# A change to a kernel

A Trainium2 kernel in raw Bass. Each change is traced through the code before it is run; then its result is given, and at the end why.

## The inputs

From the reference program:

~~~python
D_MODEL = 2048
BATCH = 1
SEQ = 256
DEPTH = 2
HEAD_DIM = 128
ATTN_HEADS = 12
ATTN_WIDTH = ATTN_HEADS * HEAD_DIM
DILATION_PATTERNS = ((128, 1), (512, 4), (2048, 16))
ATTN_BLOCK = 128
CONV_WIDTH = 1536
CONV_KERNEL = 3
RET_HEADS = 12
RET_HEAD_DIM = 128
RET_WIDTH = RET_HEADS * RET_HEAD_DIM
RET_CHUNK = 128
ROPE_BASE = 10000.0
NORM_EPS = 1e-6
IN_WIDTHS = (ATTN_WIDTH, ATTN_WIDTH, ATTN_WIDTH, ATTN_WIDTH,
             CONV_WIDTH, CONV_WIDTH, CONV_WIDTH, CONV_WIDTH,
             RET_WIDTH, RET_WIDTH, RET_WIDTH, RET_WIDTH,
             D_MODEL, D_MODEL, D_MODEL)
N_IN = sum(IN_WIDTHS)
kernel_name = "hybrid_dilated_conv_retention_gated_merge"
_drawn_inputs = setup_inputs
def setup_inputs(seed: int = 0) -> dict:
    key = jax.random.key(seed)
    ks = jax.random.split(key, 11)
    f32 = jnp.float32
    x = jax.random.normal(ks[0], (BATCH, SEQ, D_MODEL), f32)
    pre_norm_g = 1.0 + 0.1 * jax.random.normal(ks[1], (DEPTH, D_MODEL), f32)
    post_norm_g = 1.0 + 0.1 * jax.random.normal(ks[2], (DEPTH, D_MODEL), f32)
    w_in = jax.random.normal(ks[3], (DEPTH, D_MODEL, N_IN), f32) * (D_MODEL ** -0.5)
    conv_w = jax.random.normal(ks[4], (DEPTH, CONV_KERNEL, CONV_WIDTH), f32) * (CONV_KERNEL ** -0.5)
    conv_b = 0.02 * jax.random.normal(ks[5], (DEPTH, CONV_WIDTH), f32)
    w_branch_a = jax.random.normal(ks[6], (DEPTH, ATTN_WIDTH, D_MODEL), f32) * (ATTN_WIDTH ** -0.5)
    w_branch_c = jax.random.normal(ks[7], (DEPTH, CONV_WIDTH, D_MODEL), f32) * (CONV_WIDTH ** -0.5)
    w_branch_r = jax.random.normal(ks[8], (DEPTH, RET_WIDTH, D_MODEL), f32) * (RET_WIDTH ** -0.5)
    w_out = jax.random.normal(ks[9], (DEPTH, D_MODEL, D_MODEL), f32) * (D_MODEL ** -0.5)
    return {"x": x, "pre_norm_g": pre_norm_g, "post_norm_g": post_norm_g, "w_in": w_in,
            "conv_w": conv_w, "conv_b": conv_b, "w_branch_a": w_branch_a,
            "w_branch_c": w_branch_c, "w_branch_r": w_branch_r, "w_out": w_out}
def setup_inputs(seed=0):
    import zlib
    import numpy as np
    out = dict(_drawn_inputs(seed))
    spreads = {}
    factors = {'conv_b': 3.398}
    for name, (base, spread) in spreads.items():
        noise = np.random.default_rng([zlib.crc32(name.encode()), seed]).standard_normal(out[name].shape)
        drawn = base * np.exp(spread * noise) if base else spread * noise
        out[name] = __import__('jax').numpy.asarray(drawn.astype(out[name].dtype))
    for name, factor in factors.items():
        out[name] = (out[name] * factor).astype(out[name].dtype)
    return out
~~~

## The kernel

This version passes the check below. Parts that the changes do not touch are left out, as marked.

~~~python
import math
from contextlib import ExitStack
import numpy as np
import concourse.bass as bass
from concourse import mybir
F32 = mybir.dt.float32
F32R = mybir.dt.float32r
ALU = mybir.AluOpType
ACT = mybir.ActivationFunctionType
AX_X = mybir.AxisListType.X
P = 128
DEPTH = 2
D_MODEL = 2048
SEQ = 256
TILES = SEQ // P
WIDTH = 1536
HEADS = WIDTH // P
DILATIONS = ((128, 1), (512, 4), (2048, 16))
ROPE_BASE = 10000.0
EPS = 1e-6
COLS = 512
HPB = COLS // P
GROUPS = WIDTH // COLS
OUT_BLOCKS = D_MODEL // COLS
KT = D_MODEL // P
KT_MIX = WIDTH // P
CHUNK = 4
HALF = 2
RAW_SLOTS = 4
SPLIT_SLOTS = 4
SIDE_BANKS = 4
MIXERS = ("attention", "conv", "retention")
SECTION = {"attention": {"q": 0, "k": 1, "v": 2, "z": 3},
           "conv": {"u": 4, "b": 5, "c": 6, "z": 7},
           "retention": {"q": 8, "k": 9, "v": 10, "z": 11}}
ROLES = {"attention": "vqkz", "conv": "ucbz", "retention": "vqkz"}
GATES_AT = 12 * GROUPS
STEPS = {"attention": TILES + TILES + HPB + HPB + HPB // 2 + TILES,
         "conv": TILES + TILES,
         "retention": TILES + TILES + HPB + HPB // 2 + TILES}
X_STEPS = TILES * KT // HPB
MERGE_STEPS = TILES * OUT_BLOCKS
CONST_PARTS = (("ident", P), ("log_count", 3 * P), ("causal", 3 * P), ("cos", TILES * 64),
               ("sin", TILES * 64), ("neg_sin", TILES * 64), ("gamma_q", TILES * HEADS),
               ("gamma_v", TILES * HEADS))
CONST_AT, CONST_COLS = {}, 0
# ... lines 47 to 49 left out
PARAM_COLS = KT + 4 * KT_MIX
# ... lines 51 to 64 left out
BLOCKS = layer_blocks()
NBLOCKS = len(BLOCKS)
FIRST_HALF = [0]
for _b in BLOCKS:
    FIRST_HALF.append(FIRST_HALF[-1] + _b[2] // HALF)
HALVES = FIRST_HALF[-1]
CHUNKS = HALVES * HALF // CHUNK
BLOCK_OF = [n for n, _b in enumerate(BLOCKS) for _ in range(_b[2] // HALF)]
PER_BLOCK_GROUP = len(ROLES["attention"])
MIXER_BLOCKS = PER_BLOCK_GROUP * GROUPS + 2 * OUT_BLOCKS
AHEAD = SPLIT_SLOTS
def split_before(j):
    return [0] if j == 0 else [2 * j - 1, 2 * j]
X_HALVES = 2 * OUT_BLOCKS - 1
XT_PARTS = ((0, 2), (2, 4), (4, 8), (8, 12), (12, 16))
def first_block(mixer, g):
    return MIXER_BLOCKS * MIXERS.index(mixer) + PER_BLOCK_GROUP * g
def step0(mixer, g):
    before = X_STEPS
    for m in MIXERS[:MIXERS.index(mixer)]:
        before += GROUPS * STEPS[m]
    return before + g * STEPS[mixer]
MERGE_STEP0 = step0("retention", GROUPS)
SIDE_STEPS = MERGE_STEP0 + MERGE_STEPS
assert NBLOCKS % 2 == 0 and SIDE_STEPS % SIDE_BANKS == 0
assert HALVES % SPLIT_SLOTS == 0 and CHUNKS % RAW_SLOTS == 0
B = KT // HALF
def due(table, offset=0):
    out = {}
    for mixer, whats in table.items():
        for g in range(GROUPS):
            for what, at in whats:
                out.setdefault(FIRST_HALF[first_block(mixer, g)] + at + offset, []).append((what, mixer, g))
    return out
PE_DUE = due({
# ... lines 100 to 104 left out
ACT_DUE = due({
# ... lines 106 to 109 left out
DVE_DUE = due({
    "attention": [("scores", 3 * B + 4), ("sums", 4 * B + 1), ("values", 4 * B + 4), ("out", 4 * B + 6)],
    "conv": [("conv0", 2 * B + 3), ("conv1", 2 * B + 4), ("conv2", 2 * B + 5), ("gate", 4 * B),
             ("out", 4 * B + 2)],
    "retention": [("scores", 3 * B + 5), ("values", 4 * B + 1), ("norm", 4 * B + 2),
                  ("gate", 4 * B + 3), ("out", 4 * B + 6)]}, AHEAD)
EVICT_DUE = {FIRST_HALF[n + 1] - 1 + AHEAD: n for n in range(NBLOCKS)}
SQUARES_FROM = B
EVICT_DUE[SQUARES_FROM + OUT_BLOCKS + 2] = EVICT_DUE.pop(FIRST_HALF[1] - 1 + AHEAD)
MERGE_BLOCK0 = first_block("retention", GROUPS) + OUT_BLOCKS
MERGE_DUE = {FIRST_HALF[MERGE_BLOCK0 + j + 1] + 2: j for j in range(OUT_BLOCKS)}
MERGE_DRAIN_DUE = {h + AHEAD: j for h, j in MERGE_DUE.items()}
RESIDUAL_DUE = FIRST_HALF[MERGE_BLOCK0 + OUT_BLOCKS] + AHEAD + 1
def build(nc, x, xT, w_in, w_attention, w_conv, w_retention, w_out, post_g, params, consts, out):
# ... lines 124 to 131 left out
    out_rows = out.rearrange("(t p) d -> p t d", p=P)
    with ExitStack() as ctx:
        def sb(name, shape, dt=F32):
            return ctx.enter_context(nc.sbuf_tensor(name, shape, dt))
        def sem(name):
            return ctx.enter_context(nc.semaphore(name))
# ... lines 138 to 144 left out
        merged = sb("merged", [P, TILES, D_MODEL])
        gates = sb("gates", [P, TILES, D_MODEL])
        post_gain = sb("post_gain", [P, D_MODEL])
# ... lines 148 to 150 left out
        z_sb = sb("z_sb", [P, TILES, COLS])
# ... lines 152 to 155 left out
        probsT = sb("probsT", [P, HPB, 3 * P])
        par_all = sb("par_all", [P, DEPTH * PARAM_COLS])
        cst = sb("cst", [P, CONST_COLS])
        stat = sb("stat", [P, 72])
        exponent = sb("exponent", [P, 8])
        ps = [ctx.enter_context(nc.psum_tensor(f"ps{i}", [P, COLS], F32)) for i in range(8)]
        def const(name):
            a, b = CONST_AT[name]
            return cst[:, a:b]
# ... lines 165 to 169 left out
        def pre_gain(l, k):
            return par_all[:, l * PARAM_COLS + k:l * PARAM_COLS + k + 1]
        def tap(l, i, ch):
            at = l * PARAM_COLS + KT + i * KT_MIX + ch
            return par_all[:, at:at + 1]
        def conv_bias(l, ch):
            return tap(l, 3, ch)
        x_ssq, x_sum, x_rstd = stat[:, 56:64], stat[:, 0:2], stat[:, 2:4]
        y_ssq, y_sum, y_rstd = stat[:, 4:12], stat[:, 12:14], stat[:, 14:16]
        neg_max, row_sum, row_inv = stat[:, 16:24], stat[:, 24:32], stat[:, 32:40]
        o_ssq, o_rstd = stat[:, 40:48], stat[:, 48:56]
        work = probs[:, :, :].rearrange("p h c -> p (h c)")
# ... lines 182 to 186 left out
        half_done = sem("half_done")
        evicted = [sem(f"evicted{i}") for i in range(2)]
# ... lines 189 to 198 left out
        residual_in = [sem(f"residual_in{j}") for j in range(OUT_BLOCKS)]
        zeroed = sem("zeroed")
        post_gain_in = sem("post_gain_in")
        x_new = sem("x_new")
        x_squared = sem("x_squared")
        x_sum_ready = sem("x_sum_ready")
        x_mean = sem("x_mean")
# ... lines 206 to 222 left out
        merged_ready = sem("merged_ready")
        y_squared = sem("y_squared")
        y_sum_ready = sem("y_sum_ready")
        y_mean = sem("y_mean")
        y_rstd_ready = sem("y_rstd_ready")
        residual_out = sem("residual_out")
        output_out = sem("output_out")
        sp_passed = sem("sp_passed")
        pool_passed = sem("pool_passed")
        def chunk_landed(l, i):
            return raw_in[i % RAW_SLOTS], l * (16 * CHUNKS // RAW_SLOTS) + 16 * (i // RAW_SLOTS + 1)
        def done_half(l, h):
            return half_done, l * HALVES + (SPLIT_SLOTS + h + 1)
        def done_block(l, n):
            return done_half(l, FIRST_HALF[n + 1] - 1)
        def moved_out(l, n):
            return evicted[n % 2], l * (TILES * NBLOCKS // 2) + TILES * (n // 2 + 2)
        def bank_free(l, n):
            return evicted[n % 2], l * (TILES * NBLOCKS // 2) + TILES * (n // 2 + 1)
        def step_no(l, m):
            return l * SIDE_STEPS + m - X_STEPS
        def step_ready(l, m):
            return side_ready, step_no(l, m) + 1
        def step_drained(l, m):
            return drained[m % SIDE_BANKS], step_no(l, m) // SIDE_BANKS + 2
        def side_bank_free(l, m):
            return drained[m % SIDE_BANKS], step_no(l, m) // SIDE_BANKS + 1
        def x_added(l, m):
            return x_new, (l - 1) * X_STEPS + m
        def count(semaphore, per_layer):
            return lambda l, n: (semaphore, l * per_layer + n)
        group_no = {(m, g): GROUPS * i + g for i, m in enumerate(MIXERS) for g in range(GROUPS)}
# ... lines 255 to 258 left out
        def lead_no(mixer, g, t):
            return TILES * group_no[mixer, g] + t + 1
        def merge_lead_no(j, t):
            return TILES * 3 * GROUPS + TILES * j + t + 1
        def bank(n, t):
            return ps[2 * (n % 2) + t]
        def side(m):
            return ps[4 + m % SIDE_BANKS]
        def tok(t):
            return slice(t * P, (t + 1) * P)
        def head(h):
            return slice(h * P, (h + 1) * P)
        def heads4(ap):
            return ap.rearrange("p (h c) -> p h c", h=HPB)
        block = ctx.enter_context(nc.Block())
        @block.sync
        def _(sp):
            def xT_load(part):
                a, b = XT_PARTS[part]
                sp.dma_start(xT_sb[:, a:b, :], xT[:, a:b, :]).then_inc(xT_in[part], 16)
            def raw_load(l, name, tiles, col, c, a, b, i, done):
                sp.dma_start(
                    raw[:, i % RAW_SLOTS, a * COLS:b * COLS].rearrange("p (k n) -> p k n", k=b - a),
                    weights[name][:, l * tiles + c * CHUNK + a:l * tiles + c * CHUNK + b, col:col + COLS],
                ).then_inc(done, 16)
            for l in range(DEPTH):
                for n, (name, col, tiles, _what) in enumerate(BLOCKS):
                    for c in range(tiles // CHUNK):
                        i = FIRST_HALF[n] * HALF // CHUNK + c
                        if l == 0 and i == 0:
                            raw_load(l, name, tiles, col, c, 0, HALF, i, first_in)
                            xT_load(1)
                            raw_load(l, name, tiles, col, c, HALF, CHUNK, i, raw_in[0])
                            xT_load(2)
                            continue
                        sp.wait_ge(trail_ready, l * HALVES + (2 * i + 2))
                        sp.sem_inc(sp_passed, 1)
                        raw_load(l, name, tiles, col, c, 0, CHUNK, i, raw_in[i % RAW_SLOTS])
                        if l == 0 and i + 2 < len(XT_PARTS):
                            xT_load(i + 2)
                        elif l == 0 and i + 1 == RAW_SLOTS:
                            for j in range(OUT_BLOCKS):
                                cols = slice(COLS * j, COLS * (j + 1))
                                sp.dma_start(gates[:, :, cols], x_rows[:, :, cols]).then_inc(residual_in[j], 16)
            for j in range(OUT_BLOCKS):
                cols = slice(COLS * j, COLS * (j + 1))
                sp.wait_ge(*x_added(DEPTH, TILES * (j + 1)))
                sp.dma_start(out_rows[:, :, cols], gates[:, :, cols]).then_inc(output_out, 16)
            sp.wait_ge(output_out, 16 * OUT_BLOCKS)
        @block.gpsimd
        def _(pool):
            def wait(semaphore, value):
                pool.wait_ge(semaphore, value)
                pool.sem_inc(pool_passed, 1)
            def rstd(src, mean_sem, mean_value, dst, width, n):
                pool.tensor_scalar(dst, src, 1.0 / width, EPS, ALU.mult, ALU.add).then_inc(mean_sem, 1)
                pool.wait_ge(mean_sem, mean_value)
                return pool.tensor_tensor(dst, dst, exponent[:, 0:n], ALU.pow)
            pool.memset(exponent[:, :], -0.5).then_inc(zeroed, 1)
            pool.memset(prodT[:, :, 0:2], 0.0).then_inc(zeroed, 1)
            pool.wait_ge(zeroed, 2)
            pool.wait_ge(half_done, SPLIT_SLOTS + 2)
            pool.dma_start(cst[:, :], consts).then_inc(tables_in, 16)
            for l in range(DEPTH):
                for j in range(OUT_BLOCKS if l else 0):
                    cols = slice(COLS * j, COLS * (j + 1))
                    wait(*x_added(l, TILES * (j + 1)))
                    pool.dma_start(out_rows[:, :, cols], gates[:, :, cols]).then_inc(residual_out, 16)
                wait(x_sum_ready, l + 1)
                rstd(x_sum, x_mean, l + 1, x_rstd, D_MODEL, 2).then_inc(x_rstd_ready, 1)
                pool.dma_start(post_gain[:, :], post_g[l:l + 1, :].to_broadcast((P, D_MODEL))).then_inc(post_gain_in, 16)
                for g in range(GROUPS):
                    wait(o_ssq_ready, l * GROUPS + (g + 1))
                    rstd(o_ssq, o_mean, l * GROUPS + (g + 1), o_rstd, P, 8).then_inc(o_rstd_ready, 1)
                wait(y_sum_ready, l + 1)
                rstd(y_sum, y_mean, l + 1, y_rstd, D_MODEL, 2).then_inc(y_rstd_ready, 1)
            pool.wait_ge(residual_out, 16 * OUT_BLOCKS * (DEPTH - 1))
        @block.tensor
        def _(pe):
            def transposes(l, m, sources):
                pe.wait_ge(*side_bank_free(l, m))
                for i, s in enumerate(sources):
                    last = pe.transpose(side(m)[:, head(i)], s, ident)
                last.then_inc(side_ready, 1)
# ... lines 343 to 405 left out
                        pe.wait_ge(ret_gated, l * GROUPS + (g + 1))
                    for t in range(TILES):
                        transposes(l, s0 + t, [z_sb[:, t, head(h)] for h in range(HPB)])
            def wait_stationary(l, n, k):
                kind, mixer, _role, j = BLOCKS[n][3]
                if n == 0 and l == 0:
                    pe.wait_ge(xT_trail, k + 1)
                elif n == 0 and k % HPB == 0:
                    for t in range(TILES):
                        pe.wait_ge(*step_drained(l, TILES * (k // HPB) + t))
                elif kind == "branch" and j == 0 and k == 0:
                    if mixer == "conv":
                        pe.wait_ge(conv_trail, l * (TILES * GROUPS) + TILES * GROUPS)
                    else:
                        s = step0(mixer, GROUPS - 1) + STEPS[mixer] - TILES
                        for t in range(TILES):
                            pe.wait_ge(*step_drained(l, s + t))
                elif kind == "out" and j == 0 and k % HPB == 0:
                    for t in range(TILES):
                        pe.wait_ge(*step_drained(l, MERGE_STEP0 + TILES * (k // HPB) + t))
            def multiply(l, h):
                n = BLOCK_OF[h]
                kind = BLOCKS[n][3][0]
                lead, trail = (oT_lead, oT_trail) if kind == "branch" else (hT_lead, hT_trail)
                slot = h % SPLIT_SLOTS
                k0 = HALF * (h - FIRST_HALF[n])
                wait_stationary(l, n, k0)
                if k0 == 0:
                    pe.wait_ge(*bank_free(l, n))
                if l == 0 and h == 0:
                    pe.wait_ge(first_trail, 1)
                else:
                    pe.wait_ge(trail_ready, l * HALVES + (2 * RAW_SLOTS + h + 1))
                for i in range(HALF):
                    if l == 0 and n == 0 and i > 0:
                        wait_stationary(l, n, k0 + i)
                        pe.wait_ge(trail_ready, 2 * RAW_SLOTS + h + 1)
                    if l > 0 and i == 1 and h % 2 == 0 and h // 2 + 1 < OUT_BLOCKS:
                        x_steps(l, TILES * (h // 2 + 1), TILES * (h // 2 + 2))
                    k = k0 + i
                    wl = w_lead[:, slot, i * COLS:(i + 1) * COLS]
                    wt = w_trail[:, slot, i * COLS:(i + 1) * COLS]
                    for t in range(TILES):
                        acc = bank(n, t)[:, :]
                        pe.matmul(acc, lead[:, k, tok(t)], wl, start=(k == 0), stop=False)
                        pe.matmul(acc, lead[:, k, tok(t)], wt, start=False, stop=False)
                        last = pe.matmul(acc, trail[:, k, tok(t)], wl, start=False,
                                         stop=(k == BLOCKS[n][2] - 1))
                last.then_inc(half_done, 1)
            def x_steps(l, first, last):
                for m in range(first, last):
                    j, t = divmod(m, TILES)
                    pe.wait_ge(*x_added(l, m + 1))
                    transposes(l, m, [gates[:, t, head(HPB * j + i)] for i in range(HPB)])
            for l in range(DEPTH):
                if l > 0:
                    x_steps(l, 0, TILES)
                for h in range(HALVES):
                    multiply(l, h)
                    for what, mixer, g in PE_DUE.get(h, []):
                        side_steps(l, what, mixer, g)
# ... lines 467 to 469 left out
                        for t in range(TILES):
                            transposes(l, MERGE_STEP0 + TILES * j + t,
                                       [merged[:, t, head(HPB * j + i)] for i in range(HPB)])
        @block.scalar
        def _(act):
            def split_lead(l, h):
                i = h * HALF // CHUNK
                part = (h * HALF % CHUNK) * COLS
                if part == 0 or (l == 0 and h == 1):
                    act.wait_ge(*chunk_landed(l, i))
                act.wait_ge(half_done, l * HALVES + (h + 1))
                act.activation(w_lead[:, h % SPLIT_SLOTS, :], raw[:, i % RAW_SLOTS, part:part + HALF * COLS],
                               ACT.Copy).then_inc(lead_ready, 1)
            def evict(l, n):
# ... lines 484 to 507 left out
                elif kind == "out":
                    act.wait_ge(*done_block(l, n))
                    for t in range(TILES):
                        act.activation(z_sb[:, t, :], bank(n, t)[:, :], ACT.Square,
                                       accum_out=y_ssq[:, OUT_BLOCKS * t + j:OUT_BLOCKS * t + j + 1]).then_inc(y_squared, 1)
            def lead_of_step(l, s, dst):
                act.wait_ge(*step_ready(l, s))
                act.activation(dst, heads4(side(s)[:, :]), ACT.Copy).then_inc(out_lead, 1)
# ... lines 516 to 549 left out
                            act.activation(dst, heads4(work2[:, t, :]), ACT.Copy).then_inc(out_lead, 1)
                        else:
                            lead_of_step(l, s0 + t, dst)
            def x_lead_of(l, m):
                j, t = divmod(m, TILES)
                act.wait_ge(*step_ready(l, m))
                for i in range(HPB):
                    k = HPB * j + i
                    last = act.activation(hT_lead[:, k, tok(t)], side(m)[:, head(i)], ACT.Copy,
                                          scale=pre_gain(l, k))
                last.then_inc(x_lead, 1)
            def xT_lead_of(k):
                for part, (a, _b) in enumerate(XT_PARTS):
                    if k == a:
                        act.wait_ge(xT_in[part], 16)
                act.activation(hT_lead[:, k, :], xT_sb[:, k, :], ACT.Copy,
                               scale=pre_gain(0, k)).then_inc(xT_lead, 1)
# ... lines 567 to 571 left out
            for l in range(DEPTH):
# ... lines 573 to 583 left out
                    for k in range(HALF * X_HALVES, KT):
                        xT_lead_of(k)
                else:
                    for j in range(OUT_BLOCKS):
                        for h in split_before(j):
                            split_lead(l, h)
                        for t in range(TILES):
                            x_lead_of(l, TILES * j + t)
                for h in range(X_HALVES, HALVES + AHEAD):
                    if h < HALVES:
                        split_lead(l, h)
                    if 0 <= h - SQUARES_FROM < OUT_BLOCKS:
                        j = h - SQUARES_FROM
                        cols = slice(COLS * j, COLS * (j + 1))
                        for t in range(TILES):
                            if l == 0:
                                act.wait_ge(residual_in[j], 16)
                            else:
                                act.wait_ge(*x_added(l, X_STEPS))
                            c = OUT_BLOCKS * t + j
                            act.activation((v_sb, q_sb, k_sb, z_sb)[j][:, t, :], gates[:, t, cols], ACT.Square,
                                           accum_out=x_ssq[:, c:c + 1]).then_inc(x_squared, 1)
# ... lines 606 to 618 left out
                        j = MERGE_DRAIN_DUE[h]
                        for t in range(TILES):
                            lead_of_step(l, MERGE_STEP0 + TILES * j + t, hT_lead[:, HPB * j:HPB * (j + 1), tok(t)])
        @block.vector
        def _(dve):
            def split_trail(l, h):
                i = h * HALF // CHUNK
                part = (h * HALF % CHUNK) * COLS
                s = h % SPLIT_SLOTS
                dve.wait_ge(lead_ready, l * HALVES + (h + 1))
                dve.tensor_tensor(w_trail[:, s, :], raw[:, i % RAW_SLOTS, part:part + HALF * COLS],
                                  w_lead[:, s, :].bitcast(F32), ALU.subtract).then_inc(trail_ready, 1)
# ... lines 631 to 650 left out
            def evict(l, n):
# ... lines 652 to 688 left out
                elif kind == "out":
                    if j == 0:
                        dve.wait_ge(*step_ready(l, MERGE_STEP0 + MERGE_STEPS - 1))
                        dve.wait_ge(post_gain_in, l * 16 + 16)
                    for t in range(TILES):
                        dve.wait_ge(y_squared, l * (TILES * OUT_BLOCKS) + (TILES * j + t + 1))
                        if j == OUT_BLOCKS - 1 and t == TILES - 1:
                            dve.tensor_reduce(y_sum, y_ssq.rearrange("p (t j) -> p t j", t=TILES), AX_X,
                                              ALU.add).then_inc(y_sum_ready, 1)
                        dve.tensor_tensor(merged[:, t, COLS * j:COLS * (j + 1)], bank(n, t)[:, :],
                                          post_gain[:, COLS * j:COLS * (j + 1)], ALU.mult).then_inc(evicted[n % 2], 1)
                    if j == OUT_BLOCKS - 1:
                        dve.wait_ge(*moved_out(l, n))
            def trail_of_step(l, s, lead_count, lead, dst):
                dve.wait_ge(*lead_steps(l, lead_count))
                dve.tensor_tensor(dst, heads4(side(s)[:, :]), lead.bitcast(F32),
                                  ALU.subtract).then_inc(drained[s % SIDE_BANKS], 1)
# ... lines 706 to 804 left out
                                              ALU.subtract).then_inc(conv_trail, 1)
                        else:
                            trail_of_step(l, s0 + t, lead_no(mixer, g, t), lead, dst)
            def x_trail_of(l, m):
                j, t = divmod(m, TILES)
                dve.wait_ge(x_lead, (l - 1) * X_STEPS + (m + 1))
                for i in range(HPB):
                    k = HPB * j + i
                    last = dve.scalar_tensor_tensor(hT_trail[:, k, tok(t)], side(m)[:, head(i)],
                                                    pre_gain(l, k), hT_lead[:, k, tok(t)].bitcast(F32),
                                                    ALU.mult, ALU.subtract)
                last.then_inc(drained[m % SIDE_BANKS], 1)
# ... lines 817 to 819 left out
                dve.sem_inc(e, TILES)
            for d in drained:
                dve.sem_inc(d, 1)
            dve.wait_ge(zeroed, 2)
            dve.wait_ge(params_in, 16)
            def xT_trail_of(k):
                dve.wait_ge(xT_lead, k + 1)
                dve.scalar_tensor_tensor(hT_trail[:, k, :], xT_sb[:, k, :], pre_gain(0, k),
                                         hT_lead[:, k, :].bitcast(F32), ALU.mult, ALU.subtract).then_inc(xT_trail, 1)
            def add_y(l, j):
                cols = slice(COLS * j, COLS * (j + 1))
                dve.wait_ge(residual_in[j], l * 16 + 16)
                for t in range(TILES):
                    dve.scalar_tensor_tensor(gates[:, t, cols], merged[:, t, cols], y_rstd[:, t:t + 1],
                                             gates[:, t, cols], ALU.mult, ALU.add).then_inc(x_new, 1)
            for l in range(DEPTH):
                if l == 0:
                    for k in range(HALF):
# ... lines 838 to 846 left out
                    for k in range(HALF * X_HALVES, KT):
                        xT_trail_of(k)
                else:
                    dve.wait_ge(y_rstd_ready, l)
                    for j in range(OUT_BLOCKS):
                        add_y(l, j)
                        for h in split_before(j):
                            split_trail(l, h)
                        for t in range(TILES):
                            x_trail_of(l, TILES * j + t)
                for h in range(X_HALVES, HALVES + AHEAD):
                    if h < HALVES:
                        split_trail(l, h)
# ... lines 860 to 870 left out
                            trail_of_step(l, MERGE_STEP0 + TILES * j + t, merge_lead_no(j, t),
                                          hT_lead[:, HPB * j:HPB * (j + 1), tok(t)],
                                          hT_trail[:, HPB * j:HPB * (j + 1), tok(t)])
            dve.wait_ge(y_rstd_ready, DEPTH)
            for j in range(OUT_BLOCKS):
                add_y(DEPTH, j)
def constants():
    tq, tk = np.arange(SEQ)[:, None], np.arange(SEQ)[None, :]
    held = np.zeros((SEQ, SEQ))
    for window, dil in DILATIONS:
        held += (tq >= tk) & ((tq - tk) % dil == 0) & (tq - tk <= window)
    log_count = np.where(held > 0, np.log(np.maximum(held, 1.0)), -1e30)
    causal = (tk >= tq).astype(np.float64)
    parts = {
        "ident": np.eye(P),
        "log_count": np.concatenate([log_count[:P, :P], log_count[P:, :]], 1),
        "causal": np.concatenate([causal[:P, :], causal[P:, P:]], 1),
    }
    half = P // 2
    freq = (np.float32(ROPE_BASE) ** (-np.arange(half, dtype=np.float32) / np.float32(half))).astype(np.float32)
    angle = (np.arange(SEQ, dtype=np.float32)[:, None] * freq[None, :]).astype(np.float64)
    by_tile = lambda a: a.reshape(TILES, P, -1).transpose(1, 0, 2).reshape(P, -1)
    parts["cos"], parts["sin"] = by_tile(np.cos(angle)), by_tile(np.sin(angle))
    parts["neg_sin"] = -parts["sin"]
    log_gamma = np.log1p(-np.exp2(-5.0 - np.arange(HEADS)))
    decay = np.arange(SEQ).reshape(TILES, P).T[:, None, :] * log_gamma[None, :, None]
    parts["gamma_q"] = np.exp(decay).reshape(P, -1)
    parts["gamma_v"] = (np.exp(-decay) * P ** -0.5).reshape(P, -1)
    return np.concatenate([parts[n] for n, _ in CONST_PARTS], 1).astype(np.float32)
def kernel(x, pre_norm_g, post_norm_g, w_in, conv_w, conv_b, w_branch_a, w_branch_c, w_branch_r, w_out):
    import concourse.bacc as bacc
    from concourse.bass_utils import run_bass_kernel_spmd
    def by_channel(a):
        a = np.asarray(a)
        return a.reshape(DEPTH, -1, P).transpose(2, 0, 1)
# ... lines 906 to 916 left out
    aps = [nc.dram_tensor(k, v.shape, mybir.dt.from_np(v.dtype), kind="ExternalInput").ap()
           for k, v in arrays.items()]
    out = nc.dram_tensor("out", (SEQ, D_MODEL), F32, kind="ExternalOutput").ap()
# ... lines 920 to 923 left out
~~~

## The check

Each version is built for the chip and then run in the instruction-level simulator with its race detector on. The run must end, and the outputs must be finite and agree with the reference within bounds. A version can fail by a data race, a semaphore race, a deadlock, NaN or inf, wrong values, a read of memory that it has not written, or a refusal by the build. The simulator fills memory that was never written with NaN and refuses most reads of bytes that still belong to an earlier tile. The race detector takes semaphore waits and drains, with what follows from them, as order. Queue order serves between TensorE's matmuls and transposes, except in the row-tile case below; on another engine it does not order a compute instruction's write after an earlier compute instruction's read, whatever the distance. It also counts as data races, when nothing orders them, two engines on one PSUM bank and 32-partition quadrant, reads included; two matmuls from different row tiles of one tiling mode into one bank and quadrant; and two Pool instructions in which different Q7 cores both read or both write the same 16 partitions, the cores being counted from each operand's start partition. A wait on an engine's compute instruction covers its earlier compute instructions. Most reads of SBUF or PSUM bytes last written under another tensor's name are refused, padding included.

## Change 1, to the kernel above

~~~diff
--- before.py
+++ after.py
@@ -76,6 +76,10 @@
 def split_before(j):
     return [0] if j == 0 else [2 * j - 1, 2 * j]
 X_HALVES = 2 * OUT_BLOCKS - 1
+EARLY = SPLIT_SLOTS
+LAST = NBLOCKS - 1
+X_ORDER = ((0, 0), (0, 1), (1, 0), (1, 1), (0, 2), (1, 2), (0, 3), (1, 3))
+POOL_ADDS = [((0, 2), (0, 3), (1, 1), (1, 2), (1, 3))] * (DEPTH - 1) + [((0, 2), (0, 3), (1, 3))]
 XT_PARTS = ((0, 2), (2, 4), (4, 8), (8, 12), (12, 16))
 def first_block(mixer, g):
     return MIXER_BLOCKS * MIXERS.index(mixer) + PER_BLOCK_GROUP * g
@@ -113,7 +117,7 @@
              ("out", 4 * B + 2)],
     "retention": [("scores", 3 * B + 5), ("values", 4 * B + 1), ("norm", 4 * B + 2),
                   ("gate", 4 * B + 3), ("out", 4 * B + 6)]}, AHEAD)
-EVICT_DUE = {FIRST_HALF[n + 1] - 1 + AHEAD: n for n in range(NBLOCKS)}
+EVICT_DUE = {FIRST_HALF[n + 1] - 1 + AHEAD: n for n in range(NBLOCKS - 1)}
 SQUARES_FROM = B
 EVICT_DUE[SQUARES_FROM + OUT_BLOCKS + 2] = EVICT_DUE.pop(FIRST_HALF[1] - 1 + AHEAD)
 MERGE_BLOCK0 = first_block("retention", GROUPS) + OUT_BLOCKS
@@ -156,7 +160,7 @@
         probsT = sb("probsT", [P, HPB, 3 * P])
         par_all = sb("par_all", [P, DEPTH * PARAM_COLS])
         cst = sb("cst", [P, CONST_COLS])
-        stat = sb("stat", [P, 72])
+        stat = sb("stat", [P, 80])
         exponent = sb("exponent", [P, 8])
         ps = [ctx.enter_context(nc.psum_tensor(f"ps{i}", [P, COLS], F32)) for i in range(8)]
         def const(name):
@@ -175,7 +179,8 @@
         def conv_bias(l, ch):
             return tap(l, 3, ch)
         x_ssq, x_sum, x_rstd = stat[:, 56:64], stat[:, 0:2], stat[:, 2:4]
-        y_ssq, y_sum, y_rstd = stat[:, 4:12], stat[:, 12:14], stat[:, 14:16]
+        y_sum, y_rstd = stat[:, 12:14], stat[:, 14:16]
+        y_ssq = [stat[:, 64 + 8 * t:64 + 8 * t + OUT_BLOCKS + 1] for t in range(TILES)]
         neg_max, row_sum, row_inv = stat[:, 16:24], stat[:, 24:32], stat[:, 32:40]
         o_ssq, o_rstd = stat[:, 40:48], stat[:, 48:56]
         work = probs[:, :, :].rearrange("p h c -> p (h c)")
@@ -199,7 +204,9 @@
         residual_in = [sem(f"residual_in{j}") for j in range(OUT_BLOCKS)]
         zeroed = sem("zeroed")
         post_gain_in = sem("post_gain_in")
-        x_new = sem("x_new")
+        x_new = [sem(f"x_new{j}") for j in range(OUT_BLOCKS)]
+        early_done = sem("early_done")
+        y_scaled = sem("y_scaled")
         x_squared = sem("x_squared")
         x_sum_ready = sem("x_sum_ready")
         x_mean = sem("x_mean")
@@ -223,7 +230,6 @@
         merged_ready = sem("merged_ready")
         y_squared = sem("y_squared")
         y_sum_ready = sem("y_sum_ready")
-        y_mean = sem("y_mean")
         y_rstd_ready = sem("y_rstd_ready")
         residual_out = sem("residual_out")
         output_out = sem("output_out")
@@ -247,8 +253,13 @@
             return drained[m % SIDE_BANKS], step_no(l, m) // SIDE_BANKS + 2
         def side_bank_free(l, m):
             return drained[m % SIDE_BANKS], step_no(l, m) // SIDE_BANKS + 1
-        def x_added(l, m):
-            return x_new, (l - 1) * X_STEPS + m
+        def x_no(t, j):
+            return X_ORDER.index((t, j))
+        def x_added(l, t, j):
+            return x_new[j], (l - 1) * TILES + t + 1
+        def y_in_place(l, t, j):
+            n = LAST - OUT_BLOCKS + 1 + j
+            return evicted[n % 2], l * (TILES * NBLOCKS // 2) + TILES * (n // 2 + 1) + t + 1
         def count(semaphore, per_layer):
             return lambda l, n: (semaphore, l * per_layer + n)
         group_no = {(m, g): GROUPS * i + g for i, m in enumerate(MIXERS) for g in range(GROUPS)}
@@ -300,11 +311,13 @@
                             for j in range(OUT_BLOCKS):
                                 cols = slice(COLS * j, COLS * (j + 1))
                                 sp.dma_start(gates[:, :, cols], x_rows[:, :, cols]).then_inc(residual_in[j], 16)
-            for j in range(OUT_BLOCKS):
-                cols = slice(COLS * j, COLS * (j + 1))
-                sp.wait_ge(*x_added(DEPTH, TILES * (j + 1)))
-                sp.dma_start(out_rows[:, :, cols], gates[:, :, cols]).then_inc(output_out, 16)
-            sp.wait_ge(output_out, 16 * OUT_BLOCKS)
+            for t in range(TILES):
+                for j in range(OUT_BLOCKS):
+                    if t == 0 or (t, j) not in POOL_ADDS[-1]:
+                        cols = slice(COLS * j, COLS * (j + 1))
+                        sp.wait_ge(*x_added(DEPTH, t, j))
+                        sp.dma_start(out_rows[:, t, cols], gates[:, t, cols]).then_inc(output_out, 16)
+            sp.wait_ge(output_out, 16 * TILES * OUT_BLOCKS)
         @block.gpsimd
         def _(pool):
             def wait(semaphore, value):
@@ -316,13 +329,16 @@
                 return pool.tensor_tensor(dst, dst, exponent[:, 0:n], ALU.pow)
             pool.memset(exponent[:, :], -0.5).then_inc(zeroed, 1)
             pool.memset(prodT[:, :, 0:2], 0.0).then_inc(zeroed, 1)
-            pool.wait_ge(zeroed, 2)
+            for t in range(TILES):
+                pool.memset(y_ssq[t][:, OUT_BLOCKS:], EPS).then_inc(zeroed, 1)
+            pool.wait_ge(zeroed, 2 + TILES)
             pool.wait_ge(half_done, SPLIT_SLOTS + 2)
             pool.dma_start(cst[:, :], consts).then_inc(tables_in, 16)
+            scaled = 0
             for l in range(DEPTH):
                 for j in range(OUT_BLOCKS if l else 0):
                     cols = slice(COLS * j, COLS * (j + 1))
-                    wait(*x_added(l, TILES * (j + 1)))
+                    wait(*x_added(l, TILES - 1, j))
                     pool.dma_start(out_rows[:, :, cols], gates[:, :, cols]).then_inc(residual_out, 16)
                 wait(x_sum_ready, l + 1)
                 rstd(x_sum, x_mean, l + 1, x_rstd, D_MODEL, 2).then_inc(x_rstd_ready, 1)
@@ -330,8 +346,22 @@
                 for g in range(GROUPS):
                     wait(o_ssq_ready, l * GROUPS + (g + 1))
                     rstd(o_ssq, o_mean, l * GROUPS + (g + 1), o_rstd, P, 8).then_inc(o_rstd_ready, 1)
-                wait(y_sum_ready, l + 1)
-                rstd(y_sum, y_mean, l + 1, y_rstd, D_MODEL, 2).then_inc(y_rstd_ready, 1)
+                for t in range(TILES):
+                    wait(y_sum_ready, TILES * l + t + 1)
+                    pool.tensor_tensor(y_rstd[:, t:t + 1], y_sum[:, t:t + 1], exponent[:, 0:1],
+                                       ALU.pow).then_inc(y_rstd_ready, 1)
+                    pool.wait_ge(y_rstd_ready, TILES * l + t + 1)
+                    for j in range(OUT_BLOCKS):
+                        if (t, j) in POOL_ADDS[l]:
+                            cols = slice(COLS * j, COLS * (j + 1))
+                            wait(residual_in[j], 16 * (l + 2))
+                            wait(*y_in_place(l, t, j))
+                            pool.tensor_scalar(merged[:, t, cols], merged[:, t, cols], y_rstd[:, t:t + 1],
+                                               None, ALU.mult).then_inc(y_scaled, 1)
+                            scaled += 1
+                            pool.wait_ge(y_scaled, scaled)
+                            pool.tensor_tensor(gates[:, t, cols], merged[:, t, cols], gates[:, t, cols],
+                                               ALU.add).then_inc(x_new[j], 1)
             pool.wait_ge(residual_out, 16 * OUT_BLOCKS * (DEPTH - 1))
         @block.tensor
         def _(pe):
@@ -406,13 +436,13 @@
                         pe.wait_ge(ret_gated, l * GROUPS + (g + 1))
                     for t in range(TILES):
                         transposes(l, s0 + t, [z_sb[:, t, head(h)] for h in range(HPB)])
-            def wait_stationary(l, n, k):
+            def wait_stationary(l, n, k, tiles):
                 kind, mixer, _role, j = BLOCKS[n][3]
                 if n == 0 and l == 0:
                     pe.wait_ge(xT_trail, k + 1)
                 elif n == 0 and k % HPB == 0:
-                    for t in range(TILES):
-                        pe.wait_ge(*step_drained(l, TILES * (k // HPB) + t))
+                    for t in tiles:
+                        pe.wait_ge(*step_drained(l, x_no(t, k // HPB)))
                 elif kind == "branch" and j == 0 and k == 0:
                     if mixer == "conv":
                         pe.wait_ge(conv_trail, l * (TILES * GROUPS) + TILES * GROUPS)
@@ -423,14 +453,14 @@
                 elif kind == "out" and j == 0 and k % HPB == 0:
                     for t in range(TILES):
                         pe.wait_ge(*step_drained(l, MERGE_STEP0 + TILES * (k // HPB) + t))
-            def multiply(l, h):
+            def multiply(l, h, tiles=(0, 1)):
                 n = BLOCK_OF[h]
                 kind = BLOCKS[n][3][0]
                 lead, trail = (oT_lead, oT_trail) if kind == "branch" else (hT_lead, hT_trail)
                 slot = h % SPLIT_SLOTS
                 k0 = HALF * (h - FIRST_HALF[n])
-                wait_stationary(l, n, k0)
-                if k0 == 0:
+                wait_stationary(l, n, k0, tiles)
+                if k0 == 0 and tiles[0] == 0:
                     pe.wait_ge(*bank_free(l, n))
                 if l == 0 and h == 0:
                     pe.wait_ge(first_trail, 1)
@@ -438,29 +468,28 @@
                     pe.wait_ge(trail_ready, l * HALVES + (2 * RAW_SLOTS + h + 1))
                 for i in range(HALF):
                     if l == 0 and n == 0 and i > 0:
-                        wait_stationary(l, n, k0 + i)
+                        wait_stationary(l, n, k0 + i, tiles)
                         pe.wait_ge(trail_ready, 2 * RAW_SLOTS + h + 1)
-                    if l > 0 and i == 1 and h % 2 == 0 and h // 2 + 1 < OUT_BLOCKS:
-                        x_steps(l, TILES * (h // 2 + 1), TILES * (h // 2 + 2))
                     k = k0 + i
                     wl = w_lead[:, slot, i * COLS:(i + 1) * COLS]
                     wt = w_trail[:, slot, i * COLS:(i + 1) * COLS]
-                    for t in range(TILES):
+                    for t in tiles:
                         acc = bank(n, t)[:, :]
                         pe.matmul(acc, lead[:, k, tok(t)], wl, start=(k == 0), stop=False)
                         pe.matmul(acc, lead[:, k, tok(t)], wt, start=False, stop=False)
                         last = pe.matmul(acc, trail[:, k, tok(t)], wl, start=False,
                                          stop=(k == BLOCKS[n][2] - 1))
-                last.then_inc(half_done, 1)
-            def x_steps(l, first, last):
-                for m in range(first, last):
-                    j, t = divmod(m, TILES)
-                    pe.wait_ge(*x_added(l, m + 1))
-                    transposes(l, m, [gates[:, t, head(HPB * j + i)] for i in range(HPB)])
+                if tiles[-1] == TILES - 1:
+                    last.then_inc(half_done, 1)
+                elif h == HALVES - 1:
+                    last.then_inc(early_done, 1)
+            def x_step(l, t, j):
+                pe.wait_ge(*x_added(l, t, j))
+                transposes(l, x_no(t, j), [gates[:, t, head(HPB * j + i)] for i in range(HPB)])
             for l in range(DEPTH):
-                if l > 0:
-                    x_steps(l, 0, TILES)
-                for h in range(HALVES):
+                for h in range(HALVES - EARLY):
+                    if l > 0 and h < EARLY:
+                        continue
                     multiply(l, h)
                     for what, mixer, g in PE_DUE.get(h, []):
                         side_steps(l, what, mixer, g)
@@ -470,6 +499,27 @@
                         for t in range(TILES):
                             transposes(l, MERGE_STEP0 + TILES * j + t,
                                        [merged[:, t, head(HPB * j + i)] for i in range(HPB)])
+                for h in range(HALVES - EARLY, HALVES):
+                    multiply(l, h, (0,))
+                if l + 1 == DEPTH:
+                    for h in range(HALVES - EARLY, HALVES):
+                        multiply(l, h, (1,))
+                    continue
+                multiply(l, HALVES - 4, (1,))
+                multiply(l, HALVES - 3, (1,))
+                x_step(l + 1, 0, 0)
+                multiply(l, HALVES - 2, (1,))
+                x_step(l + 1, 0, 1)
+                multiply(l, HALVES - 1, (1,))
+                multiply(l + 1, 0, (0,))
+                multiply(l + 1, 1, (0,))
+                x_step(l + 1, 1, 0)
+                multiply(l + 1, 2, (0,))
+                x_step(l + 1, 1, 1)
+                multiply(l + 1, 3, (0,))
+                for h, (t, j) in enumerate(X_ORDER[EARLY:]):
+                    multiply(l + 1, h, (1,))
+                    x_step(l + 1, t, j)
         @block.scalar
         def _(act):
             def split_lead(l, h):
@@ -508,8 +558,11 @@
                 elif kind == "out":
                     act.wait_ge(*done_block(l, n))
                     for t in range(TILES):
-                        act.activation(z_sb[:, t, :], bank(n, t)[:, :], ACT.Square,
-                                       accum_out=y_ssq[:, OUT_BLOCKS * t + j:OUT_BLOCKS * t + j + 1]).then_inc(y_squared, 1)
+                        square_y(l, n, t)
+            def square_y(l, n, t):
+                j = BLOCKS[n][3][3]
+                act.activation(z_sb[:, t, :], bank(n, t)[:, :], ACT.Square, scale=D_MODEL ** -0.5,
+                               accum_out=y_ssq[t][:, j:j + 1]).then_inc(y_squared, 1)
             def lead_of_step(l, s, dst):
                 act.wait_ge(*step_ready(l, s))
                 act.activation(dst, heads4(side(s)[:, :]), ACT.Copy).then_inc(out_lead, 1)
@@ -550,8 +603,8 @@
                             act.activation(dst, heads4(work2[:, t, :]), ACT.Copy).then_inc(out_lead, 1)
                         else:
                             lead_of_step(l, s0 + t, dst)
-            def x_lead_of(l, m):
-                j, t = divmod(m, TILES)
+            def x_lead_of(l, t, j):
+                m = x_no(t, j)
                 act.wait_ge(*step_ready(l, m))
                 for i in range(HPB):
                     k = HPB * j + i
@@ -584,11 +637,25 @@
                     for k in range(HALF * X_HALVES, KT):
                         xT_lead_of(k)
                 else:
-                    for j in range(OUT_BLOCKS):
-                        for h in split_before(j):
-                            split_lead(l, h)
-                        for t in range(TILES):
-                            x_lead_of(l, TILES * j + t)
+                    act.wait_ge(early_done, l)
+                    square_y(l - 1, LAST, 0)
+                    split_lead(l, 0)
+                    x_lead_of(l, 0, 0)
+                    split_lead(l, 1)
+                    x_lead_of(l, 0, 1)
+                    act.wait_ge(*done_block(l - 1, LAST))
+                    square_y(l - 1, LAST, 1)
+                    split_lead(l, 2)
+                    split_lead(l, 3)
+                    x_lead_of(l, 1, 0)
+                    x_lead_of(l, 1, 1)
+                    x_lead_of(l, 0, 2)
+                    split_lead(l, 4)
+                    x_lead_of(l, 1, 2)
+                    split_lead(l, 5)
+                    x_lead_of(l, 0, 3)
+                    split_lead(l, 6)
+                    x_lead_of(l, 1, 3)
                 for h in range(X_HALVES, HALVES + AHEAD):
                     if h < HALVES:
                         split_lead(l, h)
@@ -599,7 +666,7 @@
                             if l == 0:
                                 act.wait_ge(residual_in[j], 16)
                             else:
-                                act.wait_ge(*x_added(l, X_STEPS))
+                                act.wait_ge(*x_added(l, TILES - 1, j))
                             c = OUT_BLOCKS * t + j
                             act.activation((v_sb, q_sb, k_sb, z_sb)[j][:, t, :], gates[:, t, cols], ACT.Square,
                                            accum_out=x_ssq[:, c:c + 1]).then_inc(x_squared, 1)
@@ -619,6 +686,15 @@
                         j = MERGE_DRAIN_DUE[h]
                         for t in range(TILES):
                             lead_of_step(l, MERGE_STEP0 + TILES * j + t, hT_lead[:, HPB * j:HPB * (j + 1), tok(t)])
+            act.wait_ge(early_done, DEPTH)
+            square_y(DEPTH - 1, LAST, 0)
+            act.wait_ge(*done_block(DEPTH - 1, LAST))
+            square_y(DEPTH - 1, LAST, 1)
+            for t, j in POOL_ADDS[-1]:
+                if t == 1:
+                    cols = slice(COLS * j, COLS * (j + 1))
+                    act.wait_ge(*x_added(DEPTH, t, j))
+                    act.dma_start(out_rows[:, t, cols], gates[:, t, cols]).then_inc(output_out, 16)
         @block.vector
         def _(dve):
             def split_trail(l, h):
@@ -692,13 +768,15 @@
                         dve.wait_ge(post_gain_in, l * 16 + 16)
                     for t in range(TILES):
                         dve.wait_ge(y_squared, l * (TILES * OUT_BLOCKS) + (TILES * j + t + 1))
-                        if j == OUT_BLOCKS - 1 and t == TILES - 1:
-                            dve.tensor_reduce(y_sum, y_ssq.rearrange("p (t j) -> p t j", t=TILES), AX_X,
-                                              ALU.add).then_inc(y_sum_ready, 1)
-                        dve.tensor_tensor(merged[:, t, COLS * j:COLS * (j + 1)], bank(n, t)[:, :],
-                                          post_gain[:, COLS * j:COLS * (j + 1)], ALU.mult).then_inc(evicted[n % 2], 1)
-                    if j == OUT_BLOCKS - 1:
-                        dve.wait_ge(*moved_out(l, n))
+                        gain_y(l, n, t)
+            def gain_y(l, n, t):
+                j = BLOCKS[n][3][3]
+                cols = slice(COLS * j, COLS * (j + 1))
+                dve.tensor_tensor(merged[:, t, cols], bank(n, t)[:, :], post_gain[:, cols],
+                                  ALU.mult).then_inc(evicted[n % 2], 1)
+            def mean_y(l, t):
+                dve.wait_ge(y_squared, l * (TILES * OUT_BLOCKS) + TILES * (OUT_BLOCKS - 1) + t + 1)
+                dve.tensor_reduce(y_sum[:, t:t + 1], y_ssq[t], AX_X, ALU.add).then_inc(y_sum_ready, 1)
             def trail_of_step(l, s, lead_count, lead, dst):
                 dve.wait_ge(*lead_steps(l, lead_count))
                 dve.tensor_tensor(dst, heads4(side(s)[:, :]), lead.bitcast(F32),
@@ -805,8 +883,8 @@
                                               ALU.subtract).then_inc(conv_trail, 1)
                         else:
                             trail_of_step(l, s0 + t, lead_no(mixer, g, t), lead, dst)
-            def x_trail_of(l, m):
-                j, t = divmod(m, TILES)
+            def x_trail_of(l, t, j):
+                m = x_no(t, j)
                 dve.wait_ge(x_lead, (l - 1) * X_STEPS + (m + 1))
                 for i in range(HPB):
                     k = HPB * j + i
@@ -820,18 +898,23 @@
                 dve.sem_inc(e, TILES)
             for d in drained:
                 dve.sem_inc(d, 1)
-            dve.wait_ge(zeroed, 2)
+            dve.wait_ge(zeroed, 2 + TILES)
             dve.wait_ge(params_in, 16)
             def xT_trail_of(k):
                 dve.wait_ge(xT_lead, k + 1)
                 dve.scalar_tensor_tensor(hT_trail[:, k, :], xT_sb[:, k, :], pre_gain(0, k),
                                          hT_lead[:, k, :].bitcast(F32), ALU.mult, ALU.subtract).then_inc(xT_trail, 1)
-            def add_y(l, j):
+            def add_y(l, t, j):
                 cols = slice(COLS * j, COLS * (j + 1))
-                dve.wait_ge(residual_in[j], l * 16 + 16)
-                for t in range(TILES):
-                    dve.scalar_tensor_tensor(gates[:, t, cols], merged[:, t, cols], y_rstd[:, t:t + 1],
-                                             gates[:, t, cols], ALU.mult, ALU.add).then_inc(x_new, 1)
+                dve.wait_ge(residual_in[j], 16 * (l + 2))
+                dve.wait_ge(*y_in_place(l, t, j))
+                dve.scalar_tensor_tensor(gates[:, t, cols], merged[:, t, cols], y_rstd[:, t:t + 1],
+                                         gates[:, t, cols], ALU.mult, ALU.add).then_inc(x_new[j], 1)
+            def finish_tile(l, t):
+                dve.wait_ge(y_rstd_ready, TILES * l + t + 1)
+                for j in range(OUT_BLOCKS):
+                    if (t, j) not in POOL_ADDS[l]:
+                        add_y(l, t, j)
             for l in range(DEPTH):
                 if l == 0:
                     for k in range(HALF):
@@ -847,13 +930,27 @@
                     for k in range(HALF * X_HALVES, KT):
                         xT_trail_of(k)
                 else:
-                    dve.wait_ge(y_rstd_ready, l)
-                    for j in range(OUT_BLOCKS):
-                        add_y(l, j)
-                        for h in split_before(j):
-                            split_trail(l, h)
-                        for t in range(TILES):
-                            x_trail_of(l, TILES * j + t)
+                    mean_y(l - 1, 0)
+                    gain_y(l - 1, LAST, 0)
+                    finish_tile(l - 1, 0)
+                    split_trail(l, 0)
+                    x_trail_of(l, 0, 0)
+                    split_trail(l, 1)
+                    x_trail_of(l, 0, 1)
+                    mean_y(l - 1, 1)
+                    gain_y(l - 1, LAST, 1)
+                    finish_tile(l - 1, 1)
+                    split_trail(l, 2)
+                    split_trail(l, 3)
+                    x_trail_of(l, 1, 0)
+                    x_trail_of(l, 1, 1)
+                    x_trail_of(l, 0, 2)
+                    split_trail(l, 4)
+                    x_trail_of(l, 1, 2)
+                    split_trail(l, 5)
+                    x_trail_of(l, 0, 3)
+                    split_trail(l, 6)
+                    x_trail_of(l, 1, 3)
                 for h in range(X_HALVES, HALVES + AHEAD):
                     if h < HALVES:
                         split_trail(l, h)
@@ -871,9 +968,10 @@
                             trail_of_step(l, MERGE_STEP0 + TILES * j + t, merge_lead_no(j, t),
                                           hT_lead[:, HPB * j:HPB * (j + 1), tok(t)],
                                           hT_trail[:, HPB * j:HPB * (j + 1), tok(t)])
-            dve.wait_ge(y_rstd_ready, DEPTH)
-            for j in range(OUT_BLOCKS):
-                add_y(DEPTH, j)
+            for t in range(TILES):
+                mean_y(DEPTH - 1, t)
+                gain_y(DEPTH - 1, LAST, t)
+                finish_tile(DEPTH - 1, t)
 def constants():
     tq, tk = np.arange(SEQ)[:, None], np.arange(SEQ)[None, :]
     held = np.zeros((SEQ, SEQ))
~~~

### Trace

1. Hunks in order.
- Constants: `EARLY` = 4, `LAST` = 63 (three mixers of 20 blocks, then 4 out blocks), `X_ORDER`, `POOL_ADDS`.
- `EVICT_DUE` drops block 63.
- `stat` grows from 72 to 80 columns; `y_ssq` becomes two 5-column views at 64 and 72.
- `x_new` becomes four semaphores; `early_done` and `y_scaled` are new; `y_mean` goes.
- `x_no`, `x_added` and `y_in_place` give new counts.
- SP and ACT store output per (t, j).
- Pool: EPS memsets, per-tile rstd, some residual adds.
- PE: `multiply` takes `tiles`; the last four halves of a layer and the first four of layer 1 run tile by tile.
- ACT: `square_y`, with a scale. DVE: `gain_y`, `mean_y`, `finish_tile`, reordered layer entry.

2. Arithmetic of the mean. `ACT.Square, scale=D_MODEL ** -0.5` gives y²/2048, and the Trainium skill's ScalarE page puts the scale before the function. Four accumulated columns plus an EPS column reduce to mean + EPS, then power -0.5. That equals the former rstd. Columns 68 and 76 are written only by `pool.memset(y_ssq[t][:, OUT_BLOCKS:], EPS)`; `zeroed` reaches 4 and DVE waits for `2 + TILES`. Columns 0 to 3 are written by ACT before the `y_squared` count that `mean_y` awaits: 7 for tile 0, 8 for tile 1 in layer 0, 15 and 16 in layer 1. Printed views of `stat` end at 64. A view in the left-out lines 182 to 186 cannot be excluded.

3. Does the split pass spoil `half_done`? Pass `(0,)` has `tiles[-1]` = 0, so only h = HALVES-1 increments, on `early_done`. Layer 1's halves 0 to 3 with `(0,)` increment nothing. Pass `(1,)` increments `half_done` in h order, so one increment per half remains. `split_lead(1, 0)` waits for HALVES+1; with the initial 4 that means half HALVES-4 has done both tiles. Four slots hold exactly the four halves needed twice. No early overwrite.

4. PSUM. LAST is odd, banks ps[2] and ps[3]. `square_y(.., 0)` reads ps[2] after `early_done`, while PE writes only ps[3]. DVE's `gain_y` of ps[2] follows `mean_y`, which awaits that square. Tile 1 repeats this on ps[3] after `done_block`. Layer 1 block 0 uses ps[0] and ps[1]; its `(0,)` pass waits `bank_free` for both tiles of block 62, and the `(1,)` pass follows on PE. `start=(k == 0)` falls once per bank, so the interleaving does not clear another group's bits.

5. Can new x overwrite hT while block 63 still reads it? `x_lead_of(1, 0, 0)` writes `hT_lead[:, 0:4, tok(0)]` after `step_ready`. That transpose follows every tile-0 pass of layer 0 on PE. The remaining tile-1 passes read `tok(1)`. `x_step(1, 1, 0)` comes after `multiply(l, HALVES - 1, (1,))`, so `tok(1)` is free as well. DVE's trail follows through `x_lead`. The half-by-half overlap touches disjoint columns.

6. Side-step counts. PE issues (0,0), (0,1), (1,0), (1,1), then `X_ORDER[EARLY:]`; ACT and DVE run the same order, steps 0 to 7. `x_trail_of` increments `drained[m % 4]` in order, and steps 4 to 7 wait for steps 0 to 3. `wait_stationary` uses `x_no(0,0)` for h=0, `x_no(0,1)` for h=2 on tile 0; 2 and 3 on tile 1; 4 and 5 at h=4; 6 and 7 at h=6. The dues skipped by the shortened PE loops: the last merge due is FIRST_HALF[60]+2, before HALVES-4 (four out blocks make 32 halves). The `PE_DUE` table is left out; transposes need a finished block, so a key below 4 is not suggested.

7. `y_in_place`. For n=60, t=0, l=0: evicted[0] ≥ 2·31+1 = 63. The initial 2, plus 60 from thirty earlier even blocks, plus 1 gives 63. For n=63, t=1: 2·32+2 = 66, against 2+62+2 = 66. Exact. It takes over the removed `moved_out` wait, so DVE's read of `merged` after its own write stays ordered.

8. Which increment can satisfy an `x_new[j]` wait? Layer 0, j=1: DVE adds (0,1), Pool adds (1,1). Pool's tile-1 work waits `y_sum_ready` ≥ 2, raised by DVE's `mean_y(.., 1)` after its tile-0 adds. Layer 1, j=2: Pool adds (0,2), DVE adds (1,2); DVE waits `y_rstd_ready` ≥ 4, raised by Pool after its tile-0 adds. A wait on a compute instruction covers the engine's earlier compute instructions, so counts t=0 then t=1 are fixed. The remaining pairs stay on one engine.

9. Pool data. The second power in a column must not pass earlier reads: Pool's own scale read is awaited through `y_scaled`, and DVE's reads precede the `mean_y` increment Pool awaits. The scale waits on `y_in_place`, the add on `y_scaled`, both on SBUF operands, which suits GpSimd. `residual_in[j]` needs 32 and 48, the former values with l shifted by one. Later writes to `merged` in layer 1 come after `x_trail_of(1,1,3)`, whose chain through `x_new[3]`, PE and ACT covers Pool's and DVE's reads.

10. Does the layer crossing lock?
- PE finishes tile 0, raising `early_done`; ACT squares; DVE reduces, gains; Pool gives rstd 1; DVE adds (0,0), (0,1).
- PE's `x_step(0,0)` follows halves HALVES-4 and -3, which also free slots for `split_lead(1,0)` and (1,1).
- PE passes -2, then `x_step(0,1)`, then -1, none needing tile-1 sums. ACT squares tile 1 after `x_lead_of(0,1)`; DVE reaches `mean_y(.., 1)` after trail (0,1).
- `split_lead(1,4)` needs half 0 on both tiles, issued before `x_step(0,2)`; 5 and 6 follow halves 1 and 2.
Every wait points to work earlier in these queues.

11. Output. SP stores four tile-0 pieces and (1,0), (1,1), (1,2); ACT stores (1,3). Eight DMAs at 16 give 128, SP's final wait. Layer 0's store waits `x_added(l, 1, j)`, a count of 2, hence both tiles. The x squares on ACT likewise wait for both.

12. Forecast. Evict, side_steps and some setup lines are partly left out, and the verdict rests on the printed ones. No fault emerged. The riskiest new access is the overwrite of hT columns `tok(0)` during block 63's second pass, closed by PE order before `x_step` and `act.wait_ge(*step_ready(l, m))`. A pass is expected.

Verdict before the run: it passes the check (chance of passing: 84 in 100).

### Result

The version passed the check. It also gave the right result on a Trainium2 chip.

## Why change 1 passed

A near version failed with a data race:

~~~text
PsumBankConflict: PSUM bank conflict (core 0): Activation READ(ps2) and the earlier DVE READ(ps2) both use PSUM bank 2, partitions 0-31, and nothing orders them: the earlier instruction is DVE instruction #813 and engine Activation is only synchronized with DVE instructions through #812.
Prior Instruction I-20501 : DVE TensorTensor wait:S[early_done]>=1 out=[dt.float32@merged_set+1536:[[4096, 128], [1, 512]]] in=[dt.float32@ps2_set:[[512, 128], [1, 512]], dt.float32@post_gain_set+1536:[[2048, 128], [1, 512]]] op=AluOpType.mult  update:S[evicted1]++1
[cut]
~~~

From that version to this one:

~~~diff
--- before.py
+++ after.py
@@ -463,6 +463,4 @@
                 if k0 == 0 and tiles[0] == 0:
                     pe.wait_ge(*bank_free(l, n))
-                    if l > 0 and n == 1:
-                        pe.wait_ge(y_squared, l * (TILES * OUT_BLOCKS))
                 if l == 0 and h == 0:
                     pe.wait_ge(first_trail, 1)
@@ -933,7 +931,6 @@
                         xT_trail_of(k)
                 else:
-                    dve.wait_ge(early_done, l)
+                    mean_y(l - 1, 0)
                     gain_y(l - 1, LAST, 0)
-                    mean_y(l - 1, 0)
                     finish_tile(l - 1, 0)
                     split_trail(l, 0)
@@ -941,5 +938,4 @@
                     split_trail(l, 1)
                     x_trail_of(l, 0, 1)
-                    dve.wait_ge(*done_block(l - 1, LAST))
                     mean_y(l - 1, 1)
                     gain_y(l - 1, LAST, 1)
@@ -973,12 +969,8 @@
                                           hT_lead[:, HPB * j:HPB * (j + 1), tok(t)],
                                           hT_trail[:, HPB * j:HPB * (j + 1), tok(t)])
-            dve.wait_ge(early_done, DEPTH)
-            gain_y(DEPTH - 1, LAST, 0)
-            mean_y(DEPTH - 1, 0)
-            finish_tile(DEPTH - 1, 0)
-            dve.wait_ge(*done_block(DEPTH - 1, LAST))
-            gain_y(DEPTH - 1, LAST, 1)
-            mean_y(DEPTH - 1, 1)
-            finish_tile(DEPTH - 1, 1)
+            for t in range(TILES):
+                mean_y(DEPTH - 1, t)
+                gain_y(DEPTH - 1, LAST, t)
+                finish_tile(DEPTH - 1, t)
 def constants():
     tq, tk = np.arange(SEQ)[:, None], np.arange(SEQ)[None, :]
~~~

The place most easily broken is bank ps2 at the layer's last block. Two engines read it: ACT in `square_y(l - 1, LAST, 0)` and DVE in `gain_y(l - 1, LAST, 0)`. The rule comes from the check and the message: two engines on one PSUM bank and quadrant conflict, reads included. The Trainium skill's PSUM page agrees and reports a ScalarE read against a VectorE read raising `PSUM_COLLISION`.

In the near version `gain_y` ran after `dve.wait_ge(early_done, l)`. That wait orders DVE after PE's matmul, not after ACT's square, which starts on the same `early_done`. The message names that pair: an Activation read of ps2 against a DVE `TensorTensor` with `wait:S[early_done]>=1`, writing `merged` at +1536 (j = 3).

Here `mean_y` comes first. Its `dve.wait_ge(y_squared, ...)` needs 7 for tile 0 and 8 for tile 1 in layer 0, then 15 and 16 in layer 1. Only ACT raises `y_squared`, in order, so the square is finished before DVE reads the bank. The final loop, `mean_y`, `gain_y`, `finish_tile`, keeps the same order. The kernel before the change had it too: its `evict` waited on `y_squared` before multiplying.

The near version's last-layer pairs have the same shape, but the message names only the layer 0 tile 0 pair. The near version on a chip is not run.

The trace in hindsight. The deciding step is 4: "DVE's `gain_y` of ps[2] follows `mean_y`, which awaits that square", repeated there for ps[3]. The counts 7, 8, 15 and 16 in step 2 recount correctly, as do 63 and 66 in step 7 and 128 in step 11. Step 12 named the hT overwrite as riskiest; the near version's run points to the ps2 reads instead, which step 4 had already closed. Step 2 left open a view of `stat` in left-out lines, and step 6 left open `PE_DUE` keys below 4. The pass shows neither broke this version.

To carry over. When a change splits a block's last drain by tile, check that, of two engines reading the same PSUM bank and quadrant, the later is ordered after the earlier, not merely after the matmul that filled it.
